# A change to a kernel

A Trainium2 kernel in Tile. Each change is traced through the code before it is run; then its result is given, and at the end why.

## The inputs

From the reference program:

~~~python
D_MODEL = 1024
BATCH = 1
SEQ = 2048
DEPTH = 2
N_MIXERS = 2
CONV_K = 4
EPS = 1e-6
M_INNER = 2 * D_MODEL
M_HEADS = 4
M_DV = M_INNER // M_HEADS
M_DK = M_DV // 2
M_CHUNK = 64
R_WIDTH = 3 * D_MODEL // 2
R_BLOCKS = 8
R_BS = R_WIDTH // R_BLOCKS
LRU_C = 8.0
N_A = (DEPTH + 1) // 2
N_B = DEPTH // 2
kernel_name = "hybrid_mlstm_rglru_trunk"
_drawn_inputs = setup_inputs
def setup_inputs(seed: int = 0) -> dict:
    key = jax.random.key(seed)
    ks = iter(jax.random.split(key, 32))
    nrm = lambda shape, scale: jax.random.normal(next(ks), shape, jnp.float32) * scale
    i_w = 3 * M_INNER + 2 * M_HEADS
    lam_u = jax.random.uniform(next(ks), (N_B, R_WIDTH), jnp.float32, 0.9, 0.999)
    sig = lam_u ** (1.0 / LRU_C)
    b_f = jnp.broadcast_to(jnp.linspace(3.0, 6.0, M_HEADS, dtype=jnp.float32), (N_A, M_HEADS))
    return {
        "x": nrm((BATCH, SEQ, D_MODEL), 1.0),
        "ln_g": 1.0 + nrm((DEPTH, D_MODEL), 0.05),
        "final_g": 1.0 + nrm((D_MODEL,), 0.05),
        "m_w_in": nrm((N_A, D_MODEL, i_w), D_MODEL ** -0.5),
        "m_conv_w": nrm((N_A, CONV_K, M_INNER), CONV_K ** -0.5),
        "m_conv_b": nrm((N_A, M_INNER), 0.02),
        "m_w_q": nrm((N_A, M_HEADS, M_DV, M_DK), M_DV ** -0.5),
        "m_w_k": nrm((N_A, M_HEADS, M_DV, M_DK), M_DV ** -0.5),
        "m_w_v": nrm((N_A, M_HEADS, M_DV, M_DV), M_DV ** -0.5),
        "m_b_i": nrm((N_A, M_HEADS), 0.1),
        "m_b_f": b_f + nrm((N_A, M_HEADS), 0.1),
        "m_norm_w": 1.0 + nrm((N_A, M_INNER), 0.05),
        "m_skip": 1.0 + nrm((N_A, M_INNER), 0.05),
        "m_w_out": nrm((N_A, M_INNER, D_MODEL), M_INNER ** -0.5),
        "r_w_in": nrm((N_B, D_MODEL, 2 * R_WIDTH), D_MODEL ** -0.5),
        "r_conv_w": nrm((N_B, CONV_K, R_WIDTH), CONV_K ** -0.5),
        "r_conv_b": nrm((N_B, R_WIDTH), 0.02),
        "r_w_a": nrm((N_B, R_BLOCKS, R_BS, R_BS), R_BS ** -0.5),
        "r_b_a": nrm((N_B, R_WIDTH), 0.02),
        "r_w_x": nrm((N_B, R_BLOCKS, R_BS, R_BS), R_BS ** -0.5),
        "r_b_x": nrm((N_B, R_WIDTH), 0.02),
        "r_lam": jnp.log(sig / (1.0 - sig)),
        "r_w_out": nrm((N_B, R_WIDTH, D_MODEL), R_WIDTH ** -0.5),
    }
def setup_inputs(seed=0):
    import zlib
    import numpy as np
    out = dict(_drawn_inputs(seed))
    spreads = {}
    factors = {'m_conv_b': 3.146,
     'm_b_i': 200.0,
     'm_skip': 3.378,
     'r_b_a': 52.608,
     'r_b_x': 23.994,
     'm_norm_w': 3.182}
    for name, (base, spread) in spreads.items():
        noise = np.random.default_rng([zlib.crc32(name.encode()), seed]).standard_normal(out[name].shape)
        drawn = base * np.exp(spread * noise) if base else spread * noise
        out[name] = __import__('jax').numpy.asarray(drawn.astype(out[name].dtype))
    for name, factor in factors.items():
        out[name] = (out[name] * factor).astype(out[name].dtype)
    return out
~~~

## The kernel

This version passes the check below. Parts that the changes do not touch are left out, as marked.

~~~python
from contextlib import ExitStack
import concourse.bass as bass
import concourse.tile as tile
from concourse import mybir
from concourse.masks import make_identity
F32 = mybir.dt.float32
F32R = mybir.dt.float32r
I32 = mybir.dt.int32
AF = mybir.ActivationFunctionType
ALU = mybir.AluOpType
PSUM = bass.MemoryType.PSUM
P = 128
T = 2048
DM = 1024
KD = DM // P
TB = 512
NTB = T // TB
NTC = T // P
H = 4
DV = 512
DK = 256
KV = DV // P
MI = H * DV
EPS = 1e-6
VEC = [("g0", 8), ("g1", 8), ("gf", 8), ("mcw", 64), ("mcb", 16), ("nw", 16), ("sk", 16),
       ("rcw", 48), ("rcb", 12), ("rba", 12), ("rbx", 12), ("lam", 12)]
VOFF = {}
_o = 0
for _n, _w in VEC:
    VOFF[_n] = _o
# ... lines 31 to 51 stand in the diff
        return self.rg.tile([P, 516], F32R, tag="wk", name=name, bufs=10)
    def psum(self, name):
        return self.pm.tile([P, 512], F32, tag="mm", name=name)
    def slot(self, w=512):
        return self.rg.tile([P, 2 * 516], F32R, tag="s", name="s")[:, 0:2 * w]
    def raw(self):
        return self.rg.tile([P, 516], F32, tag="raw", name="raw", bufs=8)[:, 0:512]
    def raws(self, src, names):
        out = {}
        for nm in names:
            out[nm] = self.raw()
            self.nc.sync.dma_start(out[nm], src[:, ("11", "21", "22", "12").index(nm)])
        return out
    def split(self, t, keep=None):
        w = t.shape[1]
        both = self.slot(w)
        hi, lo = both[:, 0:w], both[:, w:2 * w]
        self.K.split_into(hi, lo, t, "a", "v")
        if keep is not None:
            self.nc.gpsimd.dma_start(keep, both.bitcast(F32))
        return hi, lo
    def kept(self, keep, w=512):
        both = self.slot(w)
        self.nc.sync.dma_start(both.bitcast(F32), keep)
        return both[:, 0:w], both[:, w:2 * w]
    def weights(self, src, keep, again, part=None):
        if part == "early":
            A = self.raws(src, ("11", "12"))
            return {nm: self.split(A[nm]) for nm in A}
        out = {}
        if again:
            A = self.raws(src, ("22",) if part else ("11", "12", "22"))
# ... lines 84 to 89 left out
        A = self.raws(src, ("21", "22", "11", "12") if part else ("11", "21", "22", "12"))
        def comb(a, b, op):
            t = self.rg.tile([P, 516], F32, tag="sum", name="sum", bufs=3)[:, 0:512]
            self.nc.vector.tensor_tensor(t, a, b, op=op)
            return t
        if part is None:
            out["11"] = self.split(A["11"])
        s1 = comb(A["21"], A["22"], ALU.add)
        s2 = comb(s1, A["11"], ALU.subtract)
        out["s2"] = self.split(s2, keep[1])
        out["s3"] = self.split(comb(A["11"], A["21"], ALU.subtract), keep[2])
        if part is None:
            out["12"] = self.split(A["12"])
        out["s1"] = self.split(s1, keep[0])
        out["22"] = self.split(A["22"])
        out["s4"] = self.split(comb(A["12"], s2, ALU.subtract), keep[3])
        return out
    def invrms(self, acc):
        rc = self.rg.tile([P, 4], F32, tag="rc", name="rc", bufs=4)
        self.K.stats_sum(self.rg, self.pm, [acc], rc, "mm")
        return rc
    def rows(self, rc):
        pb = self.psum("rows")
        for c in range(4):
            self.nc.tensor.matmul(pb[:, c * P:(c + 1) * P], rc[:, c:c + 1].to_broadcast([P, P]), self.K.ident,
# ... lines 115 to 120 stand in the diff
        return self.places.pop((nm, j), None) or self.place(nm, j)
    def operand(self, nm, j, src, eng):
        hi, lo = (t[:, 0:TB] for t in self.take(nm, j))
        self.K.split_into(hi, lo, src, "a", eng)
        return hi, lo
    def scale(self, xs, rc, row=None, ks=range(KD)):
        pb = self.rows(rc) if rc is not None else row
        if row is not None and rc is not None:
            self.nc.scalar.copy(row, pb)
            pb = row
        for k in ks:
            self.nc.vector.scalar_tensor_tensor(xs[k], xs[k], self.K.v(self.gain, k), pb, op0=ALU.mult, op1=ALU.mult)
    def parts(self, U, xs, nm, eng):
# ... lines 134 to 139 stand in the diff
        return self.rg.tile([P, TB], F32, tag="x", name="x", bufs=8)
    def ahead(self):
        return [self.temp("t2", x, j) for x in "hl" for j in range(4)]
    def back(self, f, U, nm, j, eng):
        hi, lo = U[nm, j]
        eng.tensor_tensor(f, hi.bitcast(F32), lo.bitcast(F32), op=ALU.add)
    def backs(self, U):
        f1 = [self.temp("t1", "h", j) for j in range(4)]
        f2 = [self.temp("t4", "l", j) for j in range(4)]
        for j in range(4):
            self.back(f1[j], U, "u11", j, self.nc.vector)
            self.back(f2[j], U, "u21", j, self.nc.vector)
        return f1, f2
    def combos(self, U, xs, rc, fs, row=None, held=False):
        f1, f2 = fs
        v = self.nc.vector
        pb = self.rows(rc)
        if row is not None:
            self.nc.scalar.copy(row, pb)
            pb = row
        if held:
            us = [self.temp("t4", "l", j) for j in range(4)] + [self.temp("t1", "h", j) for j in range(4)]
        else:
            us = xs if row is not None else [self.x() for _ in range(KD)]
        for j in range(4):
            for k in (j, j + 4):
                v.scalar_tensor_tensor(us[k], xs[k], self.K.v(self.gain, k), pb, op0=ALU.mult, op1=ALU.mult)
            x12, x22 = us[j], us[j + 4]
            t = self.temp("t4", "h", j)
            v.tensor_tensor(t, x22, x12, op=ALU.subtract)
            U["t3", j] = self.operand("t3", j, t, "v")
            v.tensor_tensor(x12, x12, f1[j], op=ALU.subtract)
            v.tensor_tensor(f1[j], f1[j], t, op=ALU.add)
            U["t2", j] = self.operand("t2", j, f1[j], "v")
        for j in range(4):
            U["u22", j] = self.operand("u22", j, us[j + 4], "v")
            if held:
                us[j + 4] = f2[j]
            v.tensor_tensor(us[j + 4], f2[j], f1[j], op=ALU.subtract)
        for j in range(4):
            U["t1", j] = self.operand("t1", j, us[j], "v")
        for j in range(4):
            U["t4", j] = self.operand("t4", j, us[j + 4], "v")
    def product(self, ps, s, U, nm, first, last, resumed=None):
        hi, lo = s
# ... lines 185 to 188 left out
    def early(self, n, weights, U, out, mid=()):
        p1, late = [], None
        for i in range(n + 1):
            if i < n:
                W = weights(i)
                a = self.psum("pa")
                self.product(a, W["11"], U, "u11", True, True)
                p1.append(self.wk("p1")[:, 0:TB])
                with self.K.tc.high_priority():
                    self.nc.scalar.copy(p1[i], a)
            if late:
                self.product(late[1], late[0]["12"], U, "u21", False, True)
                out(i - 1)(0, 0, lambda d: self.nc.scalar.copy(d, late[1]))()
            late = W, a
            if i < len(mid) and mid[i]:
                mid[i]()
        return p1
    def group(self, W, U, out, mid={}, p1=None):
# ... lines 207 to 219 left out
        u2 = self.wk("u2")[:, 0:TB]
# ... lines 221 to 224 left out
        u3 = p1
# ... lines 226 to 240 left out
class Trunk:
    def __init__(self, ctx, tc, vecs, gbias):
        self.tc = tc
        self.nc = nc = tc.nc
        cp = ctx.enter_context(tc.tile_pool(name="const", bufs=1))
        self.cp = cp
        self.tail = []
        self.vec = cp.tile([P, NVEC], F32, name="vec")
        nc.sync.dma_start(self.vec, vecs)
        self.gb = cp.tile([64, 2], F32, name="gb")
        nc.sync.dma_start(self.gb, gbias)
        self.ident = cp.tile([P, P], F32, name="ident")
        make_identity(nc, self.ident)
        self.ones = cp.tile([P, 1], F32, name="ones")
        nc.vector.memset(self.ones, 1.0)
        self.one1 = cp.tile([1, 1], F32, name="one1")
        nc.vector.memset(self.one1, 1.0)
        self.mhalf = cp.tile([P, 4], F32, name="mhalf")
        nc.vector.memset(self.mhalf, -0.5)
        self.lc = cp.tile([P, 48], F32, name="lc")
        self.gT = cp.tile([P, 64], F32, name="gT")
        self.wlT = cp.tile([P, 64], F32, name="wlT")
        self.enT = cp.tile([P, 64], F32, name="enT")
        self.dl = cp.tile([P, 64], F32, name="dl")
# ... lines 265 to 271 left out
        nc.scalar.activation(le, le, AF.Exp, scale=-1.0)
# ... lines 273 to 285 left out
    def mm3(self, out, sh, sl, mh, ml, first, last, resumed=False):
        mm = self.nc.tensor.matmul
        mm(out, sh, mh, start=first, stop=False, skip_group_check=resumed)
        mm(out, sh, ml, start=False, stop=False, skip_group_check=resumed)
        mm(out, sl, mh, start=False, stop=last, skip_group_check=resumed)
    def log1p01(self, part, e, w):
        nc = self.nc
        r = e.shape[0]
        d, s, a = (part(r, w) for _ in range(3))
        nc.vector.tensor_scalar(d, e, 2.0, None, op0=ALU.add)
        nc.vector.reciprocal(d, d)
        nc.vector.tensor_tensor(s, e, d, op=ALU.mult)
        nc.vector.tensor_tensor(d, s, s, op=ALU.mult)
        co = [1.0 / (2 * k + 1) for k in range(9)]
        nc.vector.tensor_scalar(a, d, co[8], co[7], op0=ALU.mult, op1=ALU.add)
        for k in range(6, 0, -1):
            nc.vector.tensor_tensor(a, a, d, op=ALU.mult)
            nc.vector.tensor_scalar(a, a, co[k], None, op0=ALU.add)
        nc.vector.tensor_tensor(a, a, d, op=ALU.mult)
# ... lines 305 to 311 stand in the diff
            tp, rg, pm = S.tp, S.rg, S.pm
            wk, psum = S.wk, S.psum
            S.fix()
            G = tp.tile([P, 2, 64], F32, name="G")
            hist = tp.tile([P, 16, 3], F32, name="hist")
            nc.vector.memset(hist, 0.0)
            NE = 6
            first = [2 * m + 1 for m in range(NE)]
            middle = [("q", 0), ("s", 0), ("q", 1), ("s", 2), ("q", 2), ("s", 4), ("q", 3), ("s", 6)]
            middle += [("s", i) for i in (8, 10, 12, 14, 13, 15)]
            order = []
            for s in range(2):
                order += [(k, i, s) for k, i in [("early", i) for i in first[2 * s:]] + [("late", i) for i in first] + middle]
            ready = []
            def prefetch(n):
                while order and len(ready) < n + (order[0][0] == "early"):
                    kind, i, s = order.pop(0)
                    if kind == "q":
                        ready.append(q_weights(woq[i], D["wq"][i], s))
                    else:
                        ready.append(S.weights(wxz[i], D["wx"][i], s, None if kind == "s" else kind))
            def stream(n=2, ahead=True):
                if not ahead:
                    prefetch(n)
                with tc.high_priority():
                    prefetch(n)
                return ready.pop(0)
            def q_weights(src, keep, again):
                A, out = {}, {}
                for nm, q in (("11", 0), ("12", 3), ("21", 1), ("22", 2)):
                    if again and nm == "21":
                        continue
                    for kk in range(2):
                        A[nm, kk] = t = rg.tile([P, 516], F32, tag="raw", name="raw", bufs=8)
# ... lines 346 to 354 left out
                def comb(t, a, b, op):
                    nc.vector.tensor_tensor(t, a, b, op=op)
                    return t
                emit("11", both("11"))
                emit("12", both("12"))
                if again:
                    emit("s2")
                    emit("s3")
                    emit("22", both("22"))
                    emit("s1")
                    emit("s4")
                    return out
                s3 = []
                for kk in range(2):
                    s3.append(comb(rg.tile([P, 516], F32, tag="sum", name="sum", bufs=3), A["11", kk], A["21", kk],
                                   ALU.subtract))
                    comb(A["21", kk], A["21", kk], A["22", kk], ALU.add)
                    comb(A["11", kk], A["21", kk], A["11", kk], ALU.subtract)
                    comb(A["12", kk], A["12", kk], A["11", kk], ALU.subtract)
                emit("s2", both("11"))
                emit("s3", s3)
                emit("22", both("22"))
# ... lines 377 to 382 stand in the diff
                return xs
            def squares(xs, t1=False):
                acc = S.temp("t1", "l", 0) if t1 else wk("acc")[:, 0:TB]
                for k, x in enumerate(xs):
                    if k == 0:
                        nc.scalar.activation(acc, x, AF.Square)
                    else:
                        sq = S.temp("t1", "l", 1 + k % 3) if t1 else wk("sq")[:, 0:TB]
                        nc.scalar.activation(sq, x, AF.Square)
                        nc.vector.tensor_tensor(acc, acc, sq, op=ALU.add)
                return acc
            def load(b):
                xs = fetch([S.x() for _ in range(KD)], b)
                return xs, squares(xs)
            def ahead(b):
                return fetch(S.ahead(), b)
            def o_group(W, h, s, U):
                def product(banks, w, nm, first):
                    for c in range(4):
                        cs = slice(c * P, (c + 1) * P)
                        for j in range(4):
                            hi, lo = w[j // 2]
                            ns = slice(j % 2 * 258, j % 2 * 258 + 258)
                            uh, ul = U[nm, j]
                            self.mm3(banks[c][:, 0:258], uh[:, cs], ul[:, cs], hi[:, ns], lo[:, ns],
                                     first and j == 0, j == 3, not first)
                def banks(nm):
                    return [psum(nm) for _ in range(4)]
                def pair(ts, c):
                    return ts[c // 2][:, c % 2 * 258:c % 2 * 258 + 258]
# ... lines 413 to 417 left out
                def result(half, n, ps, base):
                    for c2 in range(2):
                        t = wk("os")
                        for c in (c2 * 2, c2 * 2 + 1):
# ... lines 422 to 424 left out
                            if base is None:
                                src = ps[c]
                            else:
                                nc.vector.tensor_tensor(d[:, 0:w], ps[c][:, 0:w], pair(base, c)[:, 0:w], op=ALU.add)
                                src = d
# ... lines 430 to 457 left out
            def xm_out(m2, s):
                prev = {}
                def out(mi, ni, put):
# ... lines 461 to 464 left out
                    def rest():
                        nc.vector.tensor_copy(x[:, 0:3], hist[:, m])
                        nc.vector.tensor_copy(hist[:, m], x[:, TB:TB + 3])
                        bs = slice(n * TB, (n + 1) * TB)
# ... lines 469 to 475 left out
            def z_out(m2, s):
                def out(mi, ni, put):
                    z = wk("z")[:, 0:TB]
                    self.tail.append(put(z))
                    def rest():
# ... lines 481 to 485 left out
            def out_of(i, s):
                return (z_out if i % 2 else xm_out)(i // 2, s)
            with tc.high_priority():
                xs, acc = load(0)
                prefetch(1)
                x1 = ahead(1)
                acc1 = squares(x1, True)
            pb = S.rows(S.invrms(acc))
            U = {}
            for k in range(KD):
                S.scale(xs, None, pb, (k,))
                nm = ("u11", "u21")[k // 4]
                U[nm, k % 4] = S.operand(nm, k % 4, xs[k], "v")
            ew = []
            for s in range(2):
                t = []
                def stat():
                    t[:] = [S.invrms(acc1), (xs[0:4], xs[4:8])]
                def norm():
                    S.combos(U, x1, *t, held=True)
                p1 = S.early(NE, lambda j: ew[j] if j < 2 * s else stream(1, s), U, lambda j: out_of(first[j], s),
                             ([] if s else [None, None]) + [stat, norm])
                for j, i in enumerate(first):
                    S.group(stream(), U, out_of(i, s), p1=p1[j])
# ... lines 510 to 515 stand in the diff
                            gates = self.gates(wk, pm, G, D)
                        continue
                    if s == 0 and j == 1:
                        lt = wk("lam")
                        parts = iter(range(8))
                        def lpart(r, w):
                            i = next(parts) * 64
                            return lt[0:r, i:i + w]
                        self.decay_rates(lpart)
                    next(gates, None)
                    if s == 0 and j == 5:
                        xs, acc = load(2)
                    if s or j < len(middle) - 1:
                        n2 = {}
                        if s == 0 and j == len(middle) - 3:
                            rc = []
                            n2 = {"t2": lambda: rc.append(S.invrms(acc)), "t1": lambda: S.scale(xs, rc[0])}
                        S.group(W, U, out_of(i, s), n2)
                        continue
                    V, n1 = {}, []
                    with tc.high_priority():
                        er = [S.raws(wxz[i], ("11", "12")) for i in first[0:2]]
# ... lines 538 to 545 left out
                    U = V
                    x1, acc1 = n1[0:KD], n1[KD]
# ... lines 548 to 572 left out
        nc.scalar.activation(e, e, AF.Exp, scale=-1.0)
# ... lines 574 to 600 left out
        dec, en, wl, nq = t("gdec"), t("gen"), t("gwl"), t("gnq", 1)
        nc.scalar.activation(dec, Q, AF.Exp, bias=mp, scale=-1.0)
        nc.vector.tensor_tensor(en, F, Q, op=ALU.add)
        nc.scalar.activation(en, en, AF.Exp, scale=-1.0)
        nc.vector.tensor_scalar(nq, Q[:, P - 1:P], -1.0, None, op0=ALU.mult)
        nc.scalar.activation(wl, g, AF.Exp, bias=nq)
# ... lines 607 to 616 left out
    def split_into(self, hi, lo, src, hi_eng, lo_eng):
        nc = self.nc
        if hi_eng == "a":
            a = nc.scalar.copy(hi, src)
        else:
            a = nc.vector.tensor_copy(hi, src)
        b = (nc.gpsimd if lo_eng == "p" else nc.vector).tensor_tensor(lo, src, hi.bitcast(F32), op=ALU.subtract)
        return a, b
# ... lines 625 to 630 left out
    def phase_a2(self, wq, wk, wv, D):
        tc, nc = self.tc, self.nc
        BL = 256
        NB = T // BL
        with ExitStack() as ctx:
            wp = ctx.enter_context(tc.tile_pool(name="w2", bufs=1, reuse_waits="tile"))
            xp = ctx.enter_context(tc.tile_pool(name="x2", bufs=1, reuse_waits="tile"))
            lp = ctx.enter_context(tc.tile_pool(name="l2", bufs=2, reuse_waits="tile"))
            ob = ctx.enter_context(tc.tile_pool(name="o2", bufs=1, reuse_waits="tile"))
            sp = ctx.enter_context(tc.tile_pool(name="s2", bufs=1, reuse_waits="tile"))
            va = ctx.enter_context(tc.tile_pool(name="v2", bufs=1, reuse_waits="tile"))
            dp = ctx.enter_context(tc.tile_pool(name="d2", bufs=2, reuse_waits="tile"))
            pk = ctx.enter_context(tc.tile_pool(name="psK", bufs=1, space=PSUM, reuse_waits="tile"))
            pr = ctx.enter_context(tc.tile_pool(name="psR", bufs=4, space=PSUM, reuse_waits="tile"))
            p1 = ctx.enter_context(tc.tile_pool(name="psS", bufs=1, space=PSUM, reuse_waits="tile"))
# ... lines 646 to 672 left out
                        w[nm] = (pool.tile([P, KV, 256], F32R, tag=nm + "wh", name=nm + "wh"),
                                 pool.tile([P, KV, 256], F32R, tag=nm + "wl", name=nm + "wl"))
# ... lines 675 to 853 left out
            def norm(h, b, S):
                rs = S["rs"]
                return [nc.scalar.activation(hn, hn, AF.Identity, bias=rs[:, 1, c:c + 1], scale=rs[:, 0, c:c + 1])
                        for c, hn in enumerate(S["hh"])]
# ... lines 858 to 876 left out
            S, steps = project(*blocks[0])
# ... lines 878 to 881 left out
            late = None
            for i, (h, b) in enumerate(blocks):
# ... lines 884 to 901 left out
                late = (h, b, S)
# ... lines 903 to 905 left out
            finish(*late)
    def stats_sum(self, pool, psp, sums, rc, tag):
        nc = self.nc
        ps = psp.tile([P, 512], F32, tag=tag, name="ssum")
        for c in range(4):
            for i, a in enumerate(sums):
# ... lines 912 to 914 left out
        nc.vector.tensor_scalar(x, ps[:, 0:4], 1.0 / DM, EPS, op0=ALU.mult, op1=ALU.add)
# ... lines 916 to 920 left out
            nc.tensor.matmul(pb[:, c * P:(c + 1) * P], rc[:, c:c + 1].to_broadcast([P, P]), self.ident,
                             start=True, stop=True)
        return pb
    def phase_b(self, xT, wout, rwin, rgate, rwout, D, outT):
        self.phase_b1(xT, wout, rwin, D)
        self.phase_b2(rgate, rwout, D, outT)
    def phase_b1(self, xT, wout, rwin, D):
# ... lines 928 to 943 stand in the diff
                with tc.high_priority():
# ... lines 945 to 1032 stand in the diff
            def xr_out(m2, s):
                def out(mi, ni, put):
                    m, n = m2 * 2 + mi, s * 2 + ni
                    x = wk("xr")
                    put(x[:, 3:3 + TB])
                    def rest():
                        nc.vector.tensor_copy(x[:, 0:3], hist[:, m])
                        nc.vector.tensor_copy(hist[:, m], x[:, TB:TB + 3])
                        c = wk("xc")[:, 0:TB]
                        self.conv(c, x, "rcw", "rcb", m)
                        nc.gpsimd.dma_start(D["xr"][m, :, n * TB:(n + 1) * TB], c)
                    return rest
                return out
            def g_out(m2, s):
                def out(mi, ni, put):
                    m, n = m2 * 2 + mi, s * 2 + ni
                    g = wk("g")[:, 0:TB]
                    end = s == 1 and m2 == NG - 1
# ... lines 1051 to 1053 left out
                    if end and (mi, ni) != (0, 0):
                        self.tail.append(a)
                    def rest():
                        a = nc.scalar.activation(g, g, AF.Silu)
                        if end and (mi, ni) != (0, 0):
                            self.tail.append(a)
                        nc.gpsimd.dma_start(D["g"][m, :, n * TB:(n + 1) * TB], g)
                    return rest
# ... lines 1062 to 1102 stand in the diff
        with ExitStack() as ctx:
            gp = ctx.enter_context(tc.tile_pool(name="g4", bufs=2, reuse_waits="tile"))
            tp = ctx.enter_context(tc.tile_pool(name="t4", bufs=2, reuse_waits="tile"))
            wp = ctx.enter_context(tc.tile_pool(name="w4", bufs=4, reuse_waits="tile"))
            pm = ctx.enter_context(tc.tile_pool(name="psB", bufs=8, space=PSUM, reuse_waits="tile"))
            steps = []
            lag = 5
            for t in range(8 * NTB + lag):
                if t < 8 * NTB:
                    steps.append(("g", t // 8, t % 8))
                if t >= lag:
                    steps += [("r", (t - lag) // 8, (t - lag) % 8 * 3 + i) for i in range(3)]
            order = list(steps)
            ready = []
            def fetch(kind, b, i):
                m = 896 if kind == "g" else 512
                pool = gp if kind == "g" else wp
                keep = D["gw" if kind == "g" else "ow"][i]
                if b > 0:
                    both = pool.tile([P, 2 * m], F32R, tag="w" + kind, name="w" + kind)
                    nc.sync.dma_start(both.bitcast(F32), keep)
                    return both[:, 0:m], both[:, m:2 * m]
                raw = pool.tile([P, m], F32, tag="wr" + kind, name="wr", bufs=2)
# ... lines 1126 to 1139 left out
            def kept(n):
                while len(stores) > n:
                    keep, both = stores.pop(0)
                    nc.gpsimd.dma_start(keep, both.bitcast(F32))
# ... lines 1144 to 1150 left out
            def psum(name):
                return pm.tile([P, TB], F32, tag="mm", name=name)
# ... lines 1153 to 1158 left out
            def load(b, p):
                c = tp.tile([P, 3, TB], F32, tag="xc", name="xc", bufs=4)
                hi = tp.tile([P, 3, TB], F32R, tag="xch", name="xch")
                lo = tp.tile([P, 3, TB], F32R, tag="xcl", name="xcl")
                src = D["xr"][p * 3:p * 3 + 3, :, b * TB:(b + 1) * TB]
                nc.sync.dma_start(c, src.rearrange("k p t -> p k t"))
                if b == 0 and p == 0:
                    for t in range(3):
                        self.first += self.split_into(hi[:, t], lo[:, t], c[:, t], "a", "v")
                else:
                    self.split_into(hi, lo, c, "a", "v")
                return c, hi, lo
            def gates(b, p, xs, ys):
                R = tp.tile([P, 3, TB], F32, tag="R", name="R")
                A = tp.tile([P, 3, TB], F32, tag="A", name="A")
# ... lines 1174 to 1207 left out
                hi = tp.tile([P, 3, TB], F32R, tag="yh", name="yh", bufs=4)
                lo = tp.tile([P, 3, TB], F32R, tag="yl", name="yl", bufs=4)
# ... lines 1210 to 1247 left out
                            sacc = tp.tile([P, TB], F32, tag="sacc", name="sacc", bufs=1)
                            nc.scalar.activation(sacc, x, AF.Square)
                        else:
                            sq = tp.tile([P, TB], F32, tag="sq", name="sq")
# ... lines 1252 to 1287 left out
def host(inputs):
# ... lines 1289 to 1302 left out
    wr = w[:, 2 * MI:3 * MI].reshape(2, 2, 2, P, H, 2, 256)
# ... lines 1304 to 1314 left out
    for n in "qkv":
        w = f["m_w_" + n][0]
        o["w" + n] = np.ascontiguousarray(w.reshape(H, KV, P, -1).transpose(0, 2, 1, 3))
    o["wout"] = np.ascontiguousarray(f["m_w_out"][0].reshape(16, P, DM))
# ... lines 1319 to 1324 left out
        for nm in ("r_w_a", "r_w_x"):
# ... lines 1326 to 1330 left out
                    rg[p, :, i] = m[ti * P:(ti + 1) * P, to * P:(to + 1) * P]
                    i += 1
    o["rgate"] = rg.reshape(4, P, 1792)
    o["gbias"] = np.stack([np.repeat(f["m_b_i"][0], 16), np.repeat(f["m_b_f"][0], 16)], axis=1)
    return o
def trunk_kernel(tc, xT, woq, wxz, wq, wk, wv, wout, rwin, rgate, rwout, vecs, gbias, outT):
    with ExitStack() as ctx:
        K = Trunk(ctx, tc, vecs, gbias)
# ... lines 1339 to 1348 stand in the diff
def kernel(**inputs):
    import numpy as _np
    import concourse.bacc as _bacc
    import concourse.tile as _tile
    from concourse import mybir as _mybir
    from concourse.bass_utils import run_bass_kernel_spmd as _run
    laid = host(inputs)
    nc = _bacc.Bacc("TRN2", target_bir_lowering=False, num_devices=1)
    arrays, args = {}, []
    for name in _INS:
        a = _np.ascontiguousarray(laid[name])
        arrays[f"in_{name}_dram"] = a
        args.append(nc.dram_tensor(f"in_{name}_dram", a.shape, _mybir.dt.from_np(a.dtype), kind="ExternalInput").ap())
    args.append(nc.dram_tensor("out_0_dram", (KD, P, T), F32, kind="ExternalOutput").ap())
# ... lines 1363 to 1367 left out
~~~

## The check

Each version is built for the chip and then run in the instruction-level simulator with its race detector on. The run must end, and the outputs must be finite and agree with the reference within bounds. A version can fail by a data race, a semaphore race, a deadlock, NaN or inf, wrong values, a read of memory that it has not written, or a refusal by the build. The simulator fills memory that was never written with NaN and refuses most reads of bytes that still belong to an earlier tile. Tile gives a tile its slot at its first write; tiles of one tag take their slots in the order in which the code first writes them, while other ready work may be reordered; a deadlock over slots is found when the kernel is built.

## Change 1, to the kernel above

~~~diff
--- before.py
+++ after.py
@@ -31,21 +31,22 @@
     _o += _w
 NVEC = _o
 class Slab:
-    def __init__(self, K, ctx, gain):
-        self.K, self.nc, self.gain = K, K.nc, gain
+    def __init__(self, K, ctx, gain, paired=False):
+        self.K, self.nc, self.gain, self.paired = K, K.nc, gain, paired
+        self.other = {}
+        if paired:
+            self.ta = ctx.enter_context(K.tc.tile_pool(name="ta" + gain, bufs=1, reuse_waits="tile"))
         tc = K.tc
         self.tp = ctx.enter_context(tc.tile_pool(name="tp" + gain, bufs=1, reuse_waits="tile"))
         self.rg = ctx.enter_context(tc.tile_pool(name="rg" + gain, bufs=8, reuse_waits="tile"))
         self.pm = ctx.enter_context(tc.tile_pool(name="ps" + gain, bufs=8, space=PSUM, reuse_waits="tile"))
         self.places = {}
-    def fix(self, spare=0):
-        self.spare = []
+    def fix(self):
         for nm in ("u11", "t2", "t3", "u21", "t1", "t4", "u22"):
             for j in range(4):
-                if nm == "t1" and j < spare:
-                    self.spare += [self.tp.tile([P, TB], F32, tag=f"{nm}{x}{j}", name="spare") for x in "hl"]
-                else:
-                    self.places[nm, j] = self.place(nm, j)
+                self.places[nm, j] = self.place(nm, j)
+    def pair(self, nm, j, dtype=F32):
+        return (self.ta if nm in ("t3", "u22", "t1") else self.tp).tile([P, 2 * TB], dtype, tag=f"{nm}{j}", name=f"{nm}{j}")
     def wk(self, name):
         return self.rg.tile([P, 516], F32, tag="wk", name=name, bufs=10)
     def wkr(self, name):
@@ -115,6 +116,10 @@
                              start=True, stop=True)
         return pb
     def place(self, nm, j):
+        if self.paired:
+            self.other.pop((nm, j), None)
+            t = self.pair(nm, j, F32R)
+            return t[:, 0:TB], t[:, TB:2 * TB]
         n = 516 if nm == "t3" else TB
         return tuple(self.tp.tile([P, n], F32R, tag=f"{nm}{x}{j}", name=f"{nm}{x}{j}") for x in "hl")
     def take(self, nm, j):
@@ -134,6 +139,11 @@
         for j in range(4):
             U[nm, j] = self.operand(nm, j, xs[j], eng)
     def temp(self, nm, x, j):
+        if self.paired:
+            if (nm, j) not in self.other:
+                t = self.pair(nm, j)
+                self.other[nm, j] = {"h": t[:, 0:TB], "l": t[:, TB:2 * TB]}
+            return self.other[nm, j].pop(x)
         self.places.pop((nm, j), None)
         return self.tp.tile([P, 516 if nm == "t3" else TB], F32, tag=f"{nm}{x}{j}", name="temp")[:, 0:TB]
     def x(self):
@@ -305,7 +315,7 @@
         nc.vector.scalar_tensor_tensor(a, a, 1.0, s, op0=ALU.add, op1=ALU.mult)
         nc.vector.tensor_scalar(a, a, 2.0, None, op0=ALU.mult)
         return a
-    def phase_a1(self, xT, woq, wxz, D):
+    def phase_a1(self, xT, woq, wxz, wout, D):
         tc, nc = self.tc, self.nc
         with ExitStack() as ctx:
             S = Slab(self, ctx, "g0")
@@ -377,6 +387,19 @@
                 emit("s1", both("21"))
                 emit("s4", both("12"))
                 return out
+            def wout_sums(k):
+                A = {}
+                for nm, kk, c in (("11", k, 0), ("21", k, 512), ("22", k + 8, 512), ("12", k + 8, 0)):
+                    A[nm] = S.x()
+                    nc.sync.dma_start(A[nm], wout[kk, :, c:c + 512])
+                def comb(out, a, b, op):
+                    nc.vector.tensor_tensor(A[out], A[a], A[b], op=op)
+                comb("22", "21", "22", ALU.add)
+                comb("21", "11", "21", ALU.subtract)
+                comb("11", "22", "11", ALU.subtract)
+                comb("12", "12", "11", ALU.subtract)
+                for nm, i in (("22", 0), ("11", 1), ("21", 2), ("12", 3)):
+                    S.split(A[nm], D["ws"][i, k])
             def fetch(xs, b):
                 for k, x in enumerate(xs):
                     nc.sync.dma_start(x, xT[k, :, b * TB:(b + 1) * TB])
@@ -510,6 +533,8 @@
                 gates = iter(())
                 for j, (kind, i) in enumerate(middle):
                     W = stream()
+                    if s == 1 and j < 8:
+                        wout_sums(j)
                     if kind == "q":
                         o_group(W, i, s, U)
                         if i == H - 1 and s == 1:
@@ -928,16 +953,20 @@
         tc, nc = self.tc, self.nc
         NG = 6
         with ExitStack() as ctx:
-            S = Slab(self, ctx, "g1")
+            S = Slab(self, ctx, "g1", True)
             tp, rg, wk, psum = S.tp, S.rg, S.wk, S.psum
-            S.fix(1)
             hist = tp.tile([P, 2 * NG, 3], F32, name="hist")
             nc.vector.memset(hist, 0.0)
-            order = [("w", k, 0) for _ in range(NTB) for k in range(16)]
-            alternate = [0, 1, NG, 2, NG + 1, 3, NG + 2, 4, NG + 3, 5, NG + 4, NG + 5]
-            order += [("s", i, 0) for i in alternate]
+            steps = (("u11", "11"), ("t2", "s2"), ("u21", "12"), ("t3", "s3"), ("t1", "s1"), ("t4", "22"), ("u22", "s4"))
+            order = [("w", (nm, k), s) for s in range(2) for _, nm in steps for k in range(8)]
             first = [NG + i for i in range(NG - 1)]
-            rest = [0, 1, 2, 3, 4, 5, NG + 5]
+            order += [(kind, i, 0) for kind in ("early",) for i in first]
+            alternate = []
+            for i, g in enumerate(first):
+                alternate += [("late", g), ("s", i)]
+            alternate += [("s", NG - 1), ("s", 2 * NG - 1)]
+            order += [(kind, i, 0) for kind, i in alternate]
+            rest = [0, 1, 2, 3, 4, 5, 2 * NG - 1]
             order += [("early", i, 1) for i in first[2:]] + [("late", i, 1) for i in first] + [("s", i, 1) for i in rest]
             ready = []
             def stream(n=2):
@@ -945,88 +974,119 @@
                     while order and len(ready) < n + (order[0][0] == "early"):
                         kind, i, s = order.pop(0)
                         if kind == "w":
-                            ready.append(w_weights(wout[i]))
+                            ready.append(w_weights(*i))
                         else:
                             ready.append(S.weights(rwin[i], D["wr"][i], s, None if kind == "s" else kind))
                 return ready.pop(0)
-            def w_weights(src):
-                out = []
-                for q in range(2):
-                    r = S.raw()
-                    nc.sync.dma_start(r, src[:, q * 512:(q + 1) * 512])
-                    out.append(S.split(r))
-                return out
-            ahead = [(b, k) for b in range(NTB) for k in range(16)]
+            def w_weights(nm, k):
+                if nm[0] == "s":
+                    return S.kept(D["ws"][int(nm[1]) - 1, k])
+                r = S.raw()
+                nc.sync.dma_start(r, wout[k + 8 * (nm[1] == "2"), :, 512 * (nm[0] == "2"):512 * (nm[0] == "2") + 512])
+                return S.split(r)
+            homes = ({"12": "t4", "11": "t3", "21": "t2", "22": "t1"}, {"11": "t4", "22": "t3", "12": "t2", "21": "t1"})
+            X = {}
+            def y_load(s, q, eng):
+                a, c = int(q[0]) - 1, int(q[1]) - 1
+                bs = slice((s * 2 + c) * TB, (s * 2 + c + 1) * TB)
+                for j in range(4):
+                    X[s, q, j] = t = S.pair(homes[s][q], j)
+                    k = a * 8 + j * 2
+                    eng.dma_start(t.rearrange("p (k n) -> p k n", k=2), D["y"][k:k + 2, :, bs].rearrange("k p n -> p k n"))
+            ahead = [(s, nm, k) for s in range(2) for nm, _ in steps for k in range(8)]
             ys = []
             def get_y():
                 with tc.high_priority():
                     while ahead and len(ys) < 3:
-                        b, k = ahead.pop(0)
-                        y = wk("y")[:, 0:TB]
-                        (nc.sync if b == 0 and k < 3 else nc.gpsimd).dma_start(y, D["y"][k, :, b * TB:(b + 1) * TB])
-                        hi, lo = S.wkr("yh")[:, 0:TB], S.wkr("yl")[:, 0:TB]
-                        a = self.split_into(hi, lo, y, "a" if (b, k) == (0, 0) else "v", "v")
-                        if (b, k) == (0, 0):
+                        s, nm, k = ahead.pop(0)
+                        j = k // 2
+                        def into(q, a, b, op):
+                            nc.vector.tensor_tensor(X[s, q, j], X[s, a, j], X[s, b, j], op=op)
+                        if k % 2 == 0 and nm == "t2":
+                            into("12", "22", "12", ALU.subtract)
+                            into("11", "11", "12", ALU.add)
+                        elif k % 2 == 0 and nm == "t1":
+                            into("12", "22", "11", ALU.subtract)
+                        elif k % 2 == 0 and nm == "t4":
+                            into("21", "21", "11", ALU.subtract)
+                        q = {"u11": "11", "t2": "11", "u21": "21", "t3": "12", "t1": "12", "t4": "21", "u22": "22"}[nm]
+                        src = X[s, q, j][:, k % 2 * TB:(k % 2 + 1) * TB]
+                        t = S.pair("u22", k % 4, F32R)
+                        hi, lo = t[:, 0:TB], t[:, TB:2 * TB]
+                        a = self.split_into(hi, lo, src, "a", "v")
+                        if (s, nm, k) == (0, "u11", 0):
                             self.order(a, self.tail)
                         ys.append((hi, lo))
                 return ys.pop(0)
-            def x1_out(b, sacc, prev):
-                bs = slice(b * TB, (b + 1) * TB)
-                def column(m, k, w, y):
-                    wh, wl = w[m // 4]
-                    ms = slice(m % 4 * P, (m % 4 + 1) * P)
-                    self.mm3(acc[m], wh[:, ms], wl[:, ms], y[0], y[1], k == 0, k == 15)
-                if prev is not None:
-                    rcs[prev] = S.invrms(saccs[prev])
-                acc = [psum("acc") for _ in range(KD - 1)]
-                late = []
-                held = []
-                for k in range(16):
-                    y = get_y()
-                    w = stream(3)
-                    late.append((k, w, y))
-                    if b == 0 and k < 2:
-                        held.append((k, w, y))
-                        if k < 1:
-                            continue
-                        for ms in ((0, 1, 2, 3), (4, 5, 6)):
-                            for kk, ww, yy in held:
-                                for m in ms:
-                                    column(m, kk, ww, yy)
-                    else:
-                        for m in range(KD - 1):
-                            column(m, k, w, y)
-                    if prev is not None and k == 0:
-                        xs = load(prev)
-                        if prev == 0:
+            saccs = {}
+            def put_x1(n, half, m, adds):
+                b = n
+                x = S.x()
+                nc.sync.dma_start(x, xT[half * 4 + m, :, b * TB:(b + 1) * TB])
+                for t in adds:
+                    nc.vector.tensor_tensor(x, x, t, op=ALU.add)
+                nc.gpsimd.dma_start(D["x1"][half * 4 + m, :, b * TB:(b + 1) * TB], x)
+                if b not in saccs:
+                    saccs[b] = row("sacc")
+                    nc.scalar.activation(saccs[b], x, AF.Square)
+                else:
+                    sq = wk("sq")[:, 0:TB]
+                    nc.scalar.activation(sq, x, AF.Square)
+                    nc.vector.tensor_tensor(saccs[b], saccs[b], sq, op=ALU.add)
+            def x1_slab(s):
+                banks, u2, u3 = {}, [], []
+                for i, (nm, _) in enumerate(steps):
+                    bank = {"u11": "a", "u21": "a", "t2": "b", "t3": "c", "t4": "c", "t1": "d", "u22": "d"}[nm]
+                    again = bank in banks
+                    if not again:
+                        banks[bank] = [psum("p" + bank) for _ in range(4)]
+                    acc = banks[bank]
+                    for k in range(8):
+                        uh, ul = get_y()
+                        wh, wl = stream(3)
+                        for m in range(4):
+                            ms = slice(m * P, (m + 1) * P)
+                            self.mm3(acc[m], wh[:, ms], wl[:, ms], uh, ul, not again and k == 0, k == 7, again)
+                        if s == 0 and nm == "u11" and k == 0:
+                            y_load(0, "21", nc.gpsimd)
+                        if s == 0 and nm == "t4" and k == 2:
+                            y_load(1, "11", nc.gpsimd)
+                        if s == 0 and nm == "t4" and k == 4:
+                            y_load(1, "22", nc.gpsimd)
+                        if s == 0 and nm == "u22" and k == 1:
+                            y_load(1, "12", nc.gpsimd)
+                        if s == 1 and nm == "u11" and k == 1:
+                            y_load(1, "21", nc.gpsimd)
+                        if s == 1 and nm == "u21" and k == 1:
+                            for b in range(2):
+                                rcs[b] = S.invrms(saccs[b])
+                            xs = load(0)
                             S.scale(xs, rcs[0], row("row"))
                             S.parts(U, xs[0:4], "u11", "v")
                             S.parts(U, xs[4:8], "u21", "v")
+                        if s == 1 and nm == "t4" and k == 1:
+                            x1.extend(load(1, True))
+                    for m in range(4):
+                        if nm == "u11":
+                            u2.append(wk("u2")[:, 0:TB])
+                            nc.scalar.copy(u2[m], acc[m])
+                        elif nm == "t2":
+                            nc.vector.tensor_tensor(u2[m], u2[m], acc[m], op=ALU.add)
+                        elif nm == "u21":
+                            put_x1(s * 2, 0, m, [acc[m]])
+                        elif nm == "t3":
+                            u3.append(wk("u3")[:, 0:TB])
+                            nc.vector.tensor_tensor(u3[m], u2[m], acc[m], op=ALU.add)
+                        elif nm == "t1":
+                            put_x1(s * 2 + 1, 1, m, [acc[m], u3[m]])
+                        elif nm == "t4":
+                            put_x1(s * 2, 1, m, [acc[m], u2[m]])
                         else:
-                            S.combos(U, xs, rcs[1], S.backs(U), row("row"))
-                        continue
-                    if b == 3 and k == 4:
-                        rcs[2] = S.invrms(saccs[2])
-                    if len(acc) < KD:
-                        acc.append(psum("acc"))
-                    for kk, ww, yy in late:
-                        column(KD - 1, kk, ww, yy)
-                    late = []
-                for m in range(KD):
-                    x = S.x()
-                    nc.sync.dma_start(x, xT[m, :, bs])
-                    nc.vector.tensor_tensor(x, x, acc[m], op=ALU.add)
-                    nc.gpsimd.dma_start(D["x1"][m, :, bs], x)
-                    if m == 0:
-                        nc.scalar.activation(sacc, x, AF.Square)
-                    else:
-                        sq = S.temp("t2", "hl"[m % 2], m // 2) if b < 2 else wk("sq")[:, 0:TB]
-                        nc.scalar.activation(sq, x, AF.Square)
-                        nc.vector.tensor_tensor(sacc, sacc, sq, op=ALU.add)
+                            put_x1(s * 2 + 1, 0, m, [acc[m], u2[m]])
             def row(name):
                 return rg.tile([P, 516], F32, tag="sum", name=name, bufs=3)[:, 0:TB]
-            def load(b):
-                xs = S.ahead() if b == 3 else [S.x() for _ in range(KD)]
+            def load(b, away=False):
+                xs = S.ahead() if away else [S.x() for _ in range(KD)]
                 for m, x in enumerate(xs):
                     nc.sync.dma_start(x, D["x1"][m, :, b * TB:(b + 1) * TB])
                 return xs
@@ -1062,41 +1122,48 @@
                 return out
             def out_of(i, s):
                 return g_out(i - NG, s) if i >= NG else xr_out(i, s)
-            U, rcs = {}, {}
-            saccs = {}
-            for b in range(NTB):
-                saccs[b] = S.spare[b] if b < 2 else row("sacc") if b == 2 else wk("sacc")[:, 0:TB]
-                x1_out(b, saccs[b], b - 2 if b >= 2 else None)
+            U, rcs, x1 = {}, {}, []
+            with tc.high_priority():
+                y_load(0, "11", nc.sync)
+            y_load(0, "22", nc.gpsimd)
+            y_load(0, "12", nc.gpsimd)
             for s in range(2):
+                x1_slab(s)
+            for s in range(2):
+                def norm():
+                    S.combos(U, x1, rcs[s * 2 + 1], S.backs(U))
+                def stat():
+                    for b in (2, 3):
+                        rcs[b] = S.invrms(saccs[b])
+                p1 = S.early(len(first), lambda j: ew[j] if j < 2 * s else stream(1), U, lambda j: out_of(first[j], s),
+                             (norm,) if s else (norm, stat))
+                p1 = dict(zip(first, p1))
                 if s == 1:
-                    def norm():
-                        S.combos(U, x1, rcs[3], S.backs(U))
-                    p1 = S.early(len(first), lambda j: ew[j] if j < 2 else stream(1), U, lambda j: out_of(first[j], 1),
-                                 (norm,))
-                    for j, i in enumerate(first):
-                        S.group(stream(), U, out_of(i, 1), p1=p1[j])
-                for j, i in enumerate(rest if s else alternate):
+                    for i in first:
+                        S.group(stream(), U, out_of(i, 1), p1=p1[i])
+                    for i in rest:
+                        S.group(stream(), U, out_of(i, 1))
+                    continue
+                for j, (kind, i) in enumerate(alternate):
                     W = stream()
-                    if s == 0 and j == 1:
-                        rcs[3] = S.invrms(saccs[3])
-                    if s == 0 and j == 8:
+                    if j == 8:
                         xs = load(2)
-                    if s or j < 11:
-                        S.group(W, U, out_of(i, s), {"t1": lambda: S.scale(xs, rcs[2])} if s == 0 and j == 10 else {})
+                    if j < 11:
+                        S.group(W, U, out_of(i, s), {"t1": lambda: S.scale(xs, rcs[2])} if j == 10 else {},
+                                p1.get(i) if kind == "late" else None)
                         continue
-                    V, ew = {}, []
+                    V, ew, x3 = {}, [], []
                     with tc.high_priority():
                         er = [S.raws(rwin[i], ("11", "12")) for i in first[0:2]]
                     def after_t2():
                         S.parts(V, xs[0:4], "u11", "v")
-                        x1.extend(load(3))
+                        x3.extend(load(3, True))
                     def after_u21():
                         for e, r in enumerate(er):
                             ew.append({nm: S.operand("t3", e * 2 + q, r[nm], "v") for q, nm in enumerate(r)})
                         S.parts(V, xs[4:8], "u21", "v")
-                    x1 = []
                     S.group(W, U, out_of(i, s), {"t2": after_t2, "u21": after_u21})
-                    U = V
+                    U, x1 = V, x3
     def phase_b2(self, rgate, rwout, D, outT):
         tc, nc = self.tc, self.nc
         NT = 12
@@ -1339,10 +1406,10 @@
         D = {}
         for n, shape in (("o", [NTC, P, MI]), ("xm", [16, P, T]), ("xc", [16, P, T]), ("sz", [16, P, T]),
                          ("y", [16, P, T]), ("x1", [KD, P, T]), ("xr", [12, P, T]), ("g", [12, P, T]), ("q", [64, P]), ("dec", [64, P]), ("wx", [16, 4, P, 1024]),
-                         ("wq", [H, 4, 2, P, 1032]), ("wr", [12, 4, P, 1024]),
+                         ("wq", [H, 4, 2, P, 1032]), ("wr", [12, 4, P, 1024]), ("ws", [4, 8, P, 1024]),
                          ("gw", [8, P, 1792]), ("ow", [24, P, 1024])):
             D[n] = tc.dram_tile(shape, F32, name="d_" + n)
-        K.phase_a1(xT, woq, wxz, D)
+        K.phase_a1(xT, woq, wxz, wout, D)
         K.phase_a2(wq, wk, wv, D)
         K.phase_b(xT, wout, rwin, rgate, rwout, D, outT)
 _INS = ["xT", "woq", "wxz", "wq", "wk", "wv", "wout", "rwin", "rgate", "rwout", "vecs", "gbias"]
~~~

### Trace

1. The hunks, in order.
- `Slab`: flag `paired`, dict `other`, pool `ta`. `pair` makes one [P,1024] tile per tag `f"{nm}{j}"`. `fix` loses its spare.
- `place`/`temp`: paired forms; `temp` hands out halves of a cached tile.
- `phase_a1`: gets `wout`. `wout_sums` takes four `x` tiles and four `s` slots and stores to `D["ws"]`, for s==1, j 0..7.
- `phase_b1`: the 16-step product becomes seven 8-step products per slab. y lives in tags t1..t4 and its splits in u22. PSUM groups a, b, c, d have four banks each; u2/u3 sit in `wk`, sacc in `sum`.
- Tail: `early` also runs at s=0 and late/"s" groups alternate. `D["ws"]` is [4,8,P,1024].

2. Space. Seven names × 4 × 4096 B = 114688 B for `ta` plus `tp`. The old layout had 56 tiles of 2048 B plus 16 B extra on eight t3 tiles, 114816 B. The rg tags and their bufs are those already in the class, so SBUF use does not grow.

3. Do the weight sums match their consumers? A "rc" block has output half r and input half c: `k + 8 * (nm[1] == "2")`, columns `512 * (nm[0] == "2")`. `wout_sums` loads "21" as (k,512) and "12" as (k+8,0), which agrees. It forms S1=A21+A22 in "22", S3=A11−A21 in "21", S2=S1−A11 in "11" and S4=A12−S2 in "12". The "21" slot is overwritten only after S1 has read it, and A11 only after S3 has. Stores 22→0, 11→1, 21→2, 12→3 meet `int(nm[1]) - 1`. `split` writes a [P,1024] pair and `kept` reads the same width.

4. The y sums. At t2, "12"=B22−B12=T3, then "11"=B11+T3=T2. At t1, "12"=B22−T2=B12−B11=T1. At t4, "21"=B21−T2=−T4. The reads use 11, 11, 21, 12, 12, 21, 22 for the seven names in order. Each overwrite is emitted after the previous use of that block, since `ahead` is processed strictly in order.

5. Outputs. a=P1+P2 gives C11. u2=P1+P6. c=P7−P4, so c+u2=C21, put at (s*2, 1). P5+u3, with u3=u2+P7, gives C22 at (s*2+1, 1). P5+P3+u2 gives C12 at (s*2+1, 0). The signs and positions come out right.

6. Does resuming a bank lose the partial sum? `not again and k == 0` starts only the first product in a bank. u21 reuses bank a with start=False, and no other tile owns that bank meanwhile. The Trainium skill's PSUM page says a matmul without `first_mm` adds where the bit is set, and that a synchronised read mid-group is allowed. The ACT copy to u2 and the resumed matmul touch one tile, so they are ordered. Live banks: a+b=8; b is freed after t2; a+c=8; a is freed after u21; c+d=8 at t1. At s=1, u21, k==1, the statistics need banks while b is free and c is not yet written. PSUM closes.

7. Is a y tile replaced before its last read is emitted? Call i of `get_y` handles entries through i+2.
- `y_load(1,"11")` takes t4 (X[0,"12"]) at (t4,k=2); its last read was in t1.
- `y_load(1,"22")` takes t3 (X[0,"11"]) at (t4,k=4). The last read is the `into` of k=6, and call 4 has emitted exactly that one. This closes with no entry to spare.
- `y_load(1,"12")` takes t2 (X[0,"21"]) at (u22,1); its last split (t4,7) was emitted at call (t4,5).
- `y_load(1,"21")` takes t1 (X[0,"22"]) at (s=1,u11,1); u22's k=7 was emitted at call 5 of u22.

8. Is each block loaded before its first read? Entry (1,u11,0) is handled at (0,u22,6), after "11" was loaded in t4. T2 of slab 1 begins at (1,u11,6), after "22" and "12". (1,u21,0) is handled at (1,t2,6), after "21". In slab 0, "21" is loaded after u11's first step. The split tiles rotate u22 by k%4 with at most three queued plus the one in use, so four suffice.

9. Can `other[...].pop(x)` meet a missing key? `load(1, True)` takes t2 h and l for each j once; X[1,"12"] in t2 has finished by (t4,1). `combos` then places t2 only after both `xs[j]` and `xs[j+4]` of that j are read, and `place` clears the cache. t1 gives h, t4 gives l then h, and both are cleared by their operands. Slab 1 therefore finds fresh entries, and `load(3, True)` finds t2 cleared.

10. At s=1 `norm` claims t3 while `ew` still sits there for the next early product. The new write must wait for matmuls emitted later, but those read `ew`, u11 and u21 only, and their new PSUM tile follows just the `rows` tile of `norm` in tag mm. The matmuls of `rows` read only `rc` and `ident`, not t3, so the wait has no cycle.

11. Rings. wk holds u2 (4), u3 (4) and up to two sq, against 10. With slots taken from whatever is free, u3 never needs u2's slots. In the alternating s=0 part, an "s" group after late 0 sees four remaining p1 plus its own, no more than the five a late group sees. `sum` holds sacc0, sacc1 and row; sacc2 and sacc3 come after the `invrms` of the first two. sacc2/3 are read by `stat` before any late weights want `sum`, because `stream(1)` emits no late item during `early`.

12. `wout_sums` in a1: are x tiles and `s` slots free? xs from `load(2)` ends in `norm` of s=1's `early`, before `middle`. The `s` order is W_j, from j=1 on the four stores of trip j-1, W_{j+1}, then the four stores of trip j; W_j is drained by group j, which needs nothing from the `wout_sums` of trip j. No cycle appears. The bodies of `weights` and `group` are partly left out.

13. DRAM: `load(0)` at s=1 follows all slab 0 `put_x1` writes, and saccs[0] and saccs[1] are complete after u22. `ws` is written in a1 before b1 reads it. DVE adds take one PSUM input at most. `self.order(a, self.tail)` still guards the first y split on ACT.

14. Accuracy: one more seven-product level with hi/lo splits, the same scheme as the other projections. The check's bound is not printed, so this leaves some risk.

15. No fault was found. The riskiest new access is `y_load(1,"22")` reusing the tiles of X[0,"11"]; the look-ahead `len(ys) < 3` closes it, having already emitted the k=6 `into`. The forecast is a pass, with slot waits in left-out code the main doubt.

Verdict before the run: it passes the check (chance of passing: 82 in 100).

### Result

The version passed the check. It also gave the right result on a Trainium2 chip.

## Why change 1 passed

A near version deadlocked:

~~~text
DeadlockException: Deadlock detected!
Tile sum_21528 (needed by I-21529, InstTensorTensor from kernel.py::94) is waiting for a slot of tag 'sum' (without tag= or offset=, a tile's tag is its name) of pool 'rgg1' (bufs=3); all of that tag's slots are held by sacc_20488, sacc_20815, sum_21526.
Tile raw_21672 (needed by I-21673, InstDMACopy from kernel.py::64) is waiting for a slot of tag 'raw' (without tag= or offset=, a tile's tag is its name) of pool 'rgg1' (bufs=8); all of that tag's slots are held by raw_21518, raw_21520, raw_21522, raw_21524, raw_21553, raw_21555, raw_21557, raw_21559.
[cut]
~~~

From that version to this one:

~~~diff
--- before.py
+++ after.py
@@ -1133,5 +1133,9 @@
                 def norm():
                     S.combos(U, x1, rcs[s * 2 + 1], S.backs(U))
-                p1 = S.early(len(first), lambda j: ew[j] if j < 2 * s else stream(1), U, lambda j: out_of(first[j], s), (norm,))
+                def stat():
+                    for b in (2, 3):
+                        rcs[b] = S.invrms(saccs[b])
+                p1 = S.early(len(first), lambda j: ew[j] if j < 2 * s else stream(1), U, lambda j: out_of(first[j], s),
+                             (norm,) if s else (norm, stat))
                 p1 = dict(zip(first, p1))
                 if s == 1:
@@ -1143,7 +1147,4 @@
                 for j, (kind, i) in enumerate(alternate):
                     W = stream()
-                    if j == 1:
-                        for b in (2, 3):
-                            rcs[b] = S.invrms(saccs[b])
                     if j == 8:
                         xs = load(2)
~~~

The tightest place is tag `sum`, with `bufs=3`. A "late" weight set needs three of its tiles: `s1` stays until `out["s1"] = self.split(s1, keep[0])`, `s2` until the "s4" comb, and "s3" takes another in between. At the end of slab 1, `saccs[2]` and `saccs[3]` hold two. `(norm,) if s else (norm, stat)` runs `stat` after the second trip of `early`. Early sets only load and split, and `stream(1)` requests no late set before `early` ends. So both saccs are reduced before a late comb needs a slot.

The near version reduced them at `if j == 1:`, after `W = stream()` had requested late sets. Its message fits: `sacc_20488`, `sacc_20815` and `sum_21526` (likely s1) hold the tag, and `sum_21528` (likely s2) waits. Raw tiles then pile up behind the stalled combs. The reductions' PSUM tiles come after the stalled group's in tag "mm", which likely closes the cycle; that part is cut.

In the original kernel a reduction also stood at `j == 1`, but sacc 3 lay in `wk("sacc")` and sacc 2 was reduced at `b == 3 and k == 4`.

The deciding rule, slots taken at first write in code order, comes from the check's text and the message.

The trace in hindsight. The forecast was right. Step 11 decided it: "sacc2/3 are read by `stat` before any late weights want `sum`". Recounted: the last product step leaves three early sets ready, `early` streams the other two, and the fifth call requests nothing, so no late set enters. Step 15 named the y-tile reuse as riskiest, while the near version shows the `sum` ring to be at least as tight. The pass settles the slot doubts of steps 10 to 12 for the build, and the unprinted bound of step 14. Step 12 rested on left-out lines of `weights` and `group`.

To carry over. When a statistics tile shares a small slot tag with weight combinations, check that its last read is emitted before the first prefetch that needs those slots, counting what the prefetch depth really requests.
